# A change to a kernel

A Trainium2 kernel in raw Bass. Each change is traced through the code before it is run; then its result is given, and at the end why.

## The inputs

From the reference program:

~~~python
D_MODEL = 1024
BATCH = 1
SEQ = 256
DEPTH = 2
N_MIXERS = 2
N_RET_LAYERS = (DEPTH + 1) // 2
N_CONV_LAYERS = DEPTH // 2
RET_HEADS = D_MODEL // 256
RET_QK_DIM = D_MODEL // RET_HEADS
RET_V_DIM = 2 * D_MODEL // RET_HEADS
RET_CHUNK = 128
ROPE_BASE = 10000.0
CONV_WIDTH = 31
FF_DIM = 7 * D_MODEL // 2
N_EXPERTS = 8
TOP_K = 2
EPS = 1e-6
kernel_name = "hybrid_retention_conformer_moe"
_drawn_inputs = setup_inputs
def setup_inputs(seed: int = 0) -> dict:
    key = jax.random.key(seed)
    ks = jax.random.split(key, 20)
    f32 = jnp.float32
    D, F, E = D_MODEL, FF_DIM, N_EXPERTS
    ret_in = 2 * RET_HEADS * RET_QK_DIM + 2 * RET_HEADS * RET_V_DIM
    ret_v = RET_HEADS * RET_V_DIM
    def nrm(k, shape, fan_in):
        return jax.random.normal(k, shape, f32) * (fan_in ** -0.5)
    def gain(k, shape):
        return 1.0 + 0.02 * jax.random.normal(k, shape, f32)
    def bias(k, shape):
        return 0.02 * jax.random.normal(k, shape, f32)
    return {
        "x": jax.random.normal(ks[0], (BATCH, SEQ, D), f32),
        "positions": jnp.broadcast_to(jnp.arange(SEQ, dtype=jnp.int32)[None, :], (BATCH, SEQ)),
        "norm_mix_g": gain(ks[1], (DEPTH, D)),
        "norm_ffn_g": gain(ks[2], (DEPTH, D)),
        "final_norm_g": gain(ks[3], (D,)),
        "ret_w_in": nrm(ks[4], (N_RET_LAYERS, D, ret_in), D),
        "ret_w_out": nrm(ks[5], (N_RET_LAYERS, ret_v, D), ret_v),
        "conv_w_pw1": nrm(ks[6], (N_CONV_LAYERS, D, 2 * D), D),
        "conv_b_pw1": bias(ks[7], (N_CONV_LAYERS, 2 * D)),
        "conv_w_dw": nrm(ks[8], (N_CONV_LAYERS, CONV_WIDTH, D), CONV_WIDTH),
        "conv_b_dw": bias(ks[9], (N_CONV_LAYERS, D)),
        "conv_ln_g": gain(ks[10], (N_CONV_LAYERS, D)),
        "conv_ln_b": bias(ks[11], (N_CONV_LAYERS, D)),
        "conv_w_pw2": nrm(ks[12], (N_CONV_LAYERS, D, D), D),
        "conv_b_pw2": bias(ks[13], (N_CONV_LAYERS, D)),
        "ffn_w_gu": nrm(ks[14], (N_RET_LAYERS, D, 2 * F), D),
        "ffn_w_down": nrm(ks[15], (N_RET_LAYERS, F, D), F),
        "moe_w_router": nrm(ks[16], (N_CONV_LAYERS, D, E), D),
        "moe_w_gu": nrm(ks[17], (N_CONV_LAYERS, E, D, 2 * F), D),
        "moe_w_down": nrm(ks[18], (N_CONV_LAYERS, E, F, D), F),
    }
def setup_inputs(seed=0):
    import zlib
    import numpy as np
    out = dict(_drawn_inputs(seed))
    spreads = {}
    factors = {'final_norm_g': 9.07,
     'conv_b_pw1': 3.942,
     'conv_ln_g': 2.844,
     'conv_ln_b': 6.661,
     'conv_b_pw2': 4.827}
    for name, (base, spread) in spreads.items():
        noise = np.random.default_rng([zlib.crc32(name.encode()), seed]).standard_normal(out[name].shape)
        drawn = base * np.exp(spread * noise) if base else spread * noise
        out[name] = __import__('jax').numpy.asarray(drawn.astype(out[name].dtype))
    for name, factor in factors.items():
        out[name] = (out[name] * factor).astype(out[name].dtype)
    return out
~~~

## The kernel

This version passes the check below. Parts that the changes do not touch are left out, as marked.

~~~python
import numpy as np
import concourse.bass as bass
from concourse import mybir
from contextlib import ExitStack
SEQ, D, P = 256, 1024, 128
TILES = SEQ // P
HEADS, DQK, DV = 4, 256, 512
FF, NE = 3584, 8
TAPS = 31
EPS = 1e-6
BANK = 512
DC = D // P
RAW, SPLIT = 6, 3
BLK = 2048
# ... lines 15 to 20 left out
B_MOE = B_PW2 + 4
PAD = TAPS - 1
FULL, HALF_FULL = 1, 2
FEW, WIDE = 3, 4
MOE_BLOCKS = STEPS * STEP_BLOCKS
HALF = P // 2
# ... lines 27 to 33 left out
def trunk(nc, x, positions, norm_mix_g, norm_ffn_g, final_norm_g, ret_w_in, ret_w_out, conv_w_pw1,
# ... lines 35 to 39 left out
    with ctx:
        ctx.enter_context(nc.allow_non_contiguous_dma(reason="small vectors"))
        cursor = [(nc.sbuf_base + 63) // 64 * 64]
        def at(name, shape, dt, where=None):
            size = int(np.prod(shape[1:])) * 4
            off = cursor[0] if where is None else where
            if where is None:
                cursor[0] += (size + 63) // 64 * 64
            assert off + size <= nc.sbuf_usable_end, (name, off + size)
            return nc.alloc_sbuf_tensor_at(name, shape, dt, offset=off)
        raw = [at(f"raw{i}", [P, BLK], f32) for i in range(RAW)]
        whi = [at(f"whi{i}", [P, BLK], f32r) for i in range(SPLIT)]
        wlo = [at(f"wlo{i}", [P, BLK], f32r) for i in range(SPLIT)]
# ... lines 53 to 57 left out
        xh, xl, xmix = xx[:, :, :, 0:P], xx[:, :, :, P:2 * P], xx[:, :, :, HALF:HALF + P]
# ... lines 59 to 71 left out
        stage_at = cursor[0]
        o_at = stage_at
# ... lines 74 to 87 left out
        S = at("S", [P, 2, 384], f32, r_at + 8192)
# ... lines 89 to 95 left out
        hT = at("hT", [P, 4, TILES, 2 * P], f32r, stage_at)
        hTh, hTl, hTmix = hT[:, :, :, 0:P], hT[:, :, :, P:2 * P], hT[:, :, :, HALF:HALF + P]
        sgate = at("sgate", [P, TILES, BANK], f32, stage_at + 8192)
        hid = at("hid", [P, TILES, BANK], f32, stage_at + 12288)
# ... lines 100 to 105 stand in the diff
        sq = at("sq", [P, DC, SEQ], f32, conv_at + 8192)
        unread = at("unread", [P, TILES, D], f32, conv_at + 16384)
        unread3 = at("unread3", [P, TILES, D], f32, conv_at)
        uT = at("uT", [P, DC, PAD + SEQ], f32, conv_at + 16384)
        bias2 = at("bias2", [P, D], f32, conv_at + 16384 + 9152 + 8192)
        warm = lnv[:, 0, :]
        diag = at("diag", [P, 8, P], f32, stage_at + 8192)
# ... lines 113 to 118 left out
        ring = raw + spare
# ... lines 120 to 146 left out
        both = at("both", [P, TILES], f32, m_at + 21760)
# ... lines 148 to 162 left out
        X = [xx[:, :, 0, :], xx[:, :, 1, :], xb0, xb1]
        bank = [ctx.enter_context(nc.psum_tensor(f"bank{i}", [P, BANK], f32)) for i in range(8)]
        def sem(name):
            return ctx.enter_context(nc.semaphore(name))
        arrived = [sem(f"arrived{i}") for i in range(RAW)]
        spare_in = [sem(f"spare_in{i}") for i in range(len(spare))]
        hi_done = sem("hi_done")
        lo_done = sem("lo_done")
        pe_done = sem("pe_done")
# ... lines 172 to 238 left out
        xeh2_done = sem("xeh2_done")
        y2h_done = sem("y2h_done")
        y2l_done = sem("y2l_done")
# ... lines 242 to 247 stand in the diff
        fill_set = sem("fill_set")
        table_set = sem("table_set")
        address_done = sem("address_done")
# ... lines 251 to 308 left out
        def home(block, six=0):
            turn_of = block - B_MOE
            if not isinstance(six, int) or not 0 <= turn_of < MOE_BLOCKS:
                return block % RAW
            return FIRST_RING[turn_of % (len(ring) if turn_of < MOE_BLOCKS - RAW else MOE_BLOCKS - RAW)]
        def user_before(block):
            return max((b for b in range(block) if home(b) == home(block)), default=-1)
        def landings(block, six=0):
            place = home(block, six)
            split_in_two = sum(home(b) == place for b in range(B_PW1, min(B_PW2, block + 1)))
            if isinstance(six, int) and block < B_MOE + MOE_BLOCKS:
                return sum(home(b) == place for b in range(block + 1)) + split_in_two
            count = block // RAW + 1 + split_in_two
            if block >= B_MOE:
                first = range(B_MOE, B_MOE + MOE_BLOCKS)
                count += sum(home(b) == place for b in first) - sum(b % RAW == place for b in first)
            return count
        landed_in = arrived + spare_in
        PARTS = 3
# ... lines 328 to 333 stand in the diff
            return eng.value_load(plan[0:1, 0, bass.ds(e + 1, 1)], min_val=0, max_val=3)
        def need_before(eng, e):
            return eng.value_load(plan[0:1, 0, bass.ds(e, 1)], min_val=0, max_val=3)
        def wide_before(eng, e):
            return eng.value_load(plan[0:1, 1, bass.ds(e, 1)], min_val=0, max_val=4)
        block = ctx.enter_context(nc.Block())
        @block.sync
        def _(sp):
            for t in range(TILES):
                sp.dma_start(res[:, t, :], x[0, t * P:(t + 1) * P, :]).then_inc(L[f"x{t}"], 16)
            def load(base, src, six=0):
# ... lines 345 to 351 stand in the diff
                elif place == RAW + 2:
                    sp.wait_ge(lo_done, B_MOE + 1)
                elif place == RAW + 3:
                    sp.wait_ge(lgT_ps, TILES)
                dst = ring[place][:, :].rearrange("p (c n) -> p c n", c=src.shape[1])
                sp.dma_start(dst, src).then_inc(landed_in[place], 16)
# ... lines 358 to 361 left out
            for n in range(12):
                for half in range(2):
                    load(2 * n + half, cols(ret_w_in[0], half, n * BANK))
                if n == 0:
                    sp.dma_start(posi[:, :], positions[0].rearrange("(t p) -> p t", p=P)).then_inc(L["pos"], 16)
                    sp.dma_start(freq[:, :], c_freq.partition_broadcast(P)).then_inc(L["freq"], 16)
                    for i, w in enumerate((conv_b_dw, conv_ln_g, conv_ln_b)):
                        sp.dma_start(small[i * DC:(i + 1) * DC, :], w[0].rearrange("(c p) -> c p", p=P)).then_inc(L["small"], 16)
                    sp.dma_start(small[3 * DC:5 * DC, :], conv_b_pw1[0].rearrange("(c p) -> c p", p=P)).then_inc(L["small"], 16)
                    sp.dma_start(small[5 * DC:6 * DC, :], norm_ffn_g[1].rearrange("(c p) -> c p", p=P)).then_inc(L["small"], 16)
                    sp.dma_start(wdw[:, :, :], conv_w_dw[0].rearrange("k (c p) -> (k c) p", p=P)
# ... lines 373 to 388 left out
            for b in range(8):
                q, half = b // 2, b % 2
                sp.wait_ge(lo_done, B_PW1 + b - RAW + 1)
# ... lines 392 to 417 left out
            sp.wait_ge(order_done, 1)
# ... lines 419 to 452 left out
            for t in range(TILES):
                for h in range(2):
                    sp.wait_ge(z_done, 16 + 2 * t + h + 1)
                    cols = slice(h * BANK, (h + 1) * BANK)
                    sp.dma_start(out[0, t * P:(t + 1) * P, cols], z[:, t, cols]).then_inc(out_done, 16)
            sp.wait_ge(out_done, 64)
        @block.gpsimd
        def _(pool):
# ... lines 461 to 488 left out
            def build_onehot(dst, place):
                for h in range(2):
                    for n in range(2 * TILES):
                        at_ = n % 2 * P + h * HALF
                        last = nc.gpsimd.tensor_scalar(dst[:, n // 2, at_:at_ + HALF], iota[:, h * HALF:(h + 1) * HALF],
# ... lines 494 to 496 left out
                ins.then_inc(pool_seq, 1)
                pool.wait_ge(pool_seq, n)
            pool.wait_ge(fill_set, 1)
# ... lines 500 to 505 stand in the diff
                for t in range(TILES):
                    nc.gpsimd.indirect_dma_start(out=table, out_offset=bass.IndirectOffsetOnAxis(ap=address[:, k, t:t + 1], axis=0),
                                                 in_=token[:, t:t + 1], in_offset=None).then_inc(table_done, 16)
# ... lines 509 to 511 left out
            for h in range(2):
                nc.gpsimd.dma_start(flat[1][h * HALF:(h + 1) * HALF, :], by_slot[0:HALF, :]).then_inc(table_read, 16)
            pool.wait_ge(table_read, 48)
            own(nc.gpsimd.tensor_tensor(flat[1], flat[1], flat[0], ALU.subtract), 1)
# ... lines 516 to 541 left out
        @block.scalar
        def _(act):
# ... lines 544 to 559 left out
                    nc.scalar.activation(dst, res[:, t, :], ACT.Square, accum_out=ss[:, t:t + 1]).then_inc(ss_done, 1)
            def hi(base, six=0):
                base, six = absolute(base, six)
                place = home(base, six)
# ... lines 564 to 570 stand in the diff
                        act.wait_ge(zT_done, 4 * k + 2 * t + q + 1)
                        nc.scalar.activation(xh[:, 4 * q:4 * q + 4, t, :],
                                             bank[2 * t + q][:, :].rearrange("p (c n) -> p c n", c=4),
                                             ACT.Copy).then_inc(xh_done, 1)
# ... lines 575 to 581 left out
            def vg(n):
                act.wait_ge(pe_done, 2 * n + 2)
                if n == 4:
                    act.wait_ge(acc_free, 4)
                for t in range(TILES):
                    dst = (v if n < 8 else sg)[:, n % 4, t, :]
                    last = nc.scalar.activation(dst, bank[2 * (n % 3) + t][:, :], ACT.Copy if n < 8 else ACT.Silu)
                last.then_inc(acc_free, 1)
            for n in range(1, 12):
                hi(2 * n)
                hi(2 * n + 1)
                if n == 1:
                    act.wait_ge(small_ps, 1)
                    nc.scalar.activation(smallT[:, :], bank[4][:, 256:304], ACT.Copy).then_inc(small_sb, 1)
                    nc.scalar.activation(wdwT[:, :], bank[4][:, 0:248], ACT.Copy).then_inc(small_sb, 1)
# ... lines 597 to 604 left out
            for h in range(HEADS):
                act.wait_ge(qkT_done, 2 * h + 1)
                nc.scalar.activation(qT[:, 2 * h:2 * h + 2, :], bank[QKT[2 * h]][:, :].rearrange("p (c n) -> p c n", c=2),
                                     ACT.Copy).then_inc(qTc, 1)
# ... lines 609 to 614 left out
            def oTh_evac(h):
                for t in range(TILES):
                    act.wait_ge(oT_ps, 2 * h + t + 1)
                    nc.scalar.activation(oTh[:, 4 * h:4 * h + 4, t * P:(t + 1) * P],
                                         bank[6 + t][:, :].rearrange("p (c n) -> p c n", c=4), ACT.Copy).then_inc(oTh_done, 1)
# ... lines 620 to 641 left out
            def silu(s, before, tiles, scaled=False):
                act.wait_ge(pe_done, before)
# ... lines 644 to 692 left out
            def gate_sigmoid(q):
                act.wait_ge(pe_done, B_PW1 + 2 * q + 2)
# ... lines 695 to 733 left out
            for t in range(TILES):
                act.wait_ge(lnr_done, 1)
                nc.scalar.activation(diag[:, t, :], ident, ACT.Copy, scale=lnv[:, 1, t:t + 1]).then_inc(lnd_done, 1)
            for c in range(DC):
# ... lines 738 to 740 left out
                nc.scalar.activation(xh[:, c, :, :], y[:, c, :].rearrange("p (t n) -> p t n", t=TILES), ACT.Copy).then_inc(vh_done, 1)
# ... lines 742 to 744 left out
            for t in range(TILES):
# ... lines 746 to 748 left out
                nc.scalar.activation(hT32[:, 0:4, t * P:(t + 1) * P],
                                     bank[2 * t][:, :].rearrange("p (c n) -> p c n", c=4), ACT.Copy).then_inc(hT32_done, 1)
            squares(3, (1,))
            for t in range(TILES):
                act.wait_ge(lgT_ps, t + 1)
                nc.scalar.activation(lgT[:, t * P:(t + 1) * P], bank[4 + t][0:NE, 0:P], ACT.Copy).then_inc(lgT_done, 1)
            for t in range(TILES):
                act.wait_ge(z_done, 12 + 2 * t + 2)
                act.wait_ge(rstd_done, 6 + t + 1)
                nc.scalar.activation(z[:, t, :], z[:, t, :], ACT.Copy, scale=rstd[:, t:t + 1]).then_inc(zn_done, 1)
            hi(B_MOE + 2)
            nc.scalar.activation(identr[:, :], ident, ACT.Copy).then_inc(identr_done, 1)
# ... lines 761 to 766 left out
            def xh_gathered(e, banks=bank):
                for q in range(2):
                    act.wait_ge(gather_ps, 2 * e + q + 1)
                    nc.scalar.activation(xh[:, 4 * q:4 * q + 4, 0, :], banks[q][:, :].rearrange("p (c n) -> p c n", c=4),
                                         ACT.Copy).then_inc(xeh_done, 1)
# ... lines 772 to 777 left out
            def ohT_evac(e, tiles):
                act.wait_ge(ohT_ps, e + 1)
                nc.scalar.activation(onehotT[:, 0:tiles, :],
                                     bank[6][:, 0:tiles * SEQ].rearrange("p (s n) -> p s n", s=tiles),
                                     ACT.Copy).then_inc(ohT_done, 1)
            def y_hi(used):
                act.wait_ge(pe_done, used)
                for n in range(2):
                    nc.scalar.activation(yh[:, 0, n * BANK:(n + 1) * BANK], DOWN[0][n][:, :], ACT.Copy).then_inc(yh_done, 1)
            def y_hi2(used):
                act.wait_ge(pe_done, used)
# ... lines 789 to 817 left out
            def gate_out(s, before):
                act.wait_ge(pe_done, before)
                act.wait_ge(hid_done, 2 * s)
                act.wait_ge(hT_ps, 2 * s)
                nc.scalar.activation(gate_in, bank[0][:, :], ACT.Copy).then_inc(silu_done, 1)
            def up_out(before):
                act.wait_ge(pe_done, before)
                nc.scalar.activation(up_in, bank[2][:, :], ACT.Copy).then_inc(hid_done, 1)
# ... lines 826 to 829 left out
            def hidT_hi(s):
                act.wait_ge(hid_done, 2 * s)
                nc.scalar.activation(hT[:, :, 0, HALF:P], hidT, ACT.Copy).then_inc(hTh_done, 1)
# ... lines 833 to 858 left out
            def side_gates_out(before):
                act.wait_ge(pe_done, before)
                nc.scalar.activation(side_hid[:, 1, :], SIDE_BANKS[1][:, :], ACT.Copy).then_inc(gate1_out, 1)
# ... lines 862 to 924 left out
            def side_y_hi():
                act.wait_ge(side_done, 1)
                act.wait_ge(tile1_free, 2 * MAINS)
                for n in range(2):
                    nc.scalar.activation(yh[:, 0, n * BANK:(n + 1) * BANK], SIDE_DOWN[0][n][:, :], ACT.Copy).then_inc(yh_done, 1)
                nc.scalar.activation(yh[:, 1, :], acc[:, :], ACT.Copy).then_inc(side_yh_done, 1)
# ... lines 931 to 938 left out
                hidden_hi(s + STEPS, kind)
            def main_onehotT_out(i):
                act.wait_ge(ohT_ps, i + SOLO + 1)
# ... lines 942 to 948 stand in the diff
                for i in steps_of(part):
                    few_step(e, i)
                if part == PARTS - 1:
# ... lines 952 to 964 left out
            def solo_body(e, need):
                if isinstance(e, int):
                    for part in range(PARTS):
                        with act.If(need < 1):
                            part_few(e, part)
                        with act.Else():
                            with act.If(need > 1):
                                part_full(e, part, 2)
                            with act.Else():
# ... lines 974 to 1011 left out
            nc.scalar.activation(onehotT[:, 0, :], bank[5][:, 0:SEQ], ACT.Copy).then_inc(ohT_done, 1)
            act.wait_ge(side_ohT_ps, 1)
            nc.scalar.activation(side_onehotT[:, :, :], bank[4][:, :].rearrange("p (s n) -> p s n", s=2),
                                 ACT.Copy).then_inc(side_ohT_done, 1)
            act.wait_ge(side_gather_ps, 1)
            for q in range(4):
                for t, xb in enumerate((xb0, xb1)):
                    nc.scalar.activation(xb[:, 2 * q:2 * q + 2, 0:P], SIDE_ROWS[q][:, :, t, :],
                                         ACT.Copy).then_inc(side_xh_done, 1)
            with act.Fori(0, MAINS - 1) as i:
# ... lines 1022 to 1026 left out
                with act.Else():
                    main_round(i, FULL)
# ... lines 1029 to 1036 left out
                with act.Else():
                    next_main(i, FULL)
# ... lines 1039 to 1041 left out
            with act.Else():
                last_round(FULL)
            act.wait_ge(pe_done, B_MOE + MOE_BLOCKS * NE)
            for n in range(2):
                nc.scalar.activation(last_yh[:, n * BANK:(n + 1) * BANK], DOWN[0][n][:, :], ACT.Copy).then_inc(yh_done, 1)
            squares(4)
        @block.vector
        def _(dve):
            seq = [0]
            def own(ins):
                seq[0] += 1
                ins.then_inc(dve_seq, 1)
                dve.wait_ge(dve_seq, seq[0])
            def lo(base, six=0):
# ... lines 1056 to 1062 stand in the diff
            def normalise(k, t, halves=(0, 1)):
                dve.wait_ge(L[f"gain{k}"], 16)
                dve.wait_ge(rstd_done, 2 * k + t + 1)
                for h in halves:
# ... lines 1067 to 1075 left out
            def xl_evac(k, tiles=range(TILES)):
                for t in tiles:
                    for q in range(2):
                        dve.wait_ge(xh_done, 4 * k + 2 * t + q + 1)
                        nc.vector.tensor_tensor(xl[:, 4 * q:4 * q + 4, t, :],
                                                bank[2 * t + q][:, :].rearrange("p (c n) -> p c n", c=4),
                                                xh[:, 4 * q:4 * q + 4, t, :].bitcast(f32),
                                                ALU.subtract).then_inc(xl_done, 1)
# ... lines 1084 to 1119 left out
            def rope(n):
                dve.wait_ge(pe_done, 2 * n + 2)
# ... lines 1122 to 1156 left out
            def head(h):
# ... lines 1158 to 1166 left out
                for t in range(TILES):
                    m = 2 * h + t
                    nc.vector.scalar_tensor_tensor(o[:, h, t, :], bank[OB[h] + t][:, :], mv[:, m, 0:1], sg[:, h, t, :],
                                                   ALU.subtract, ALU.mult).then_inc(o_free, 1)
            def oTl_evac(h):
                for t in range(TILES):
                    dve.wait_ge(oTh_done, 2 * h + t + 1)
                    nc.vector.tensor_tensor(oTl[:, 4 * h:4 * h + 4, t * P:(t + 1) * P],
                                            bank[6 + t][:, :].rearrange("p (c n) -> p c n", c=4),
                                            oTh[:, 4 * h:4 * h + 4, t * P:(t + 1) * P].bitcast(f32),
                                            ALU.subtract).then_inc(oTl_done, 1)
# ... lines 1178 to 1196 left out
            def residual(n, used, banks=DOWN):
                for t in range(TILES):
                    if t == 0:
                        dve.wait_ge(half_down, n)
                    else:
                        dve.wait_ge(pe_done, used)
# ... lines 1203 to 1226 left out
            dve.wait_ge(pe_done, B_FFN)
# ... lines 1228 to 1233 left out
            def hidden_scaled(s, used):
                dve.wait_ge(pe_done, used)
# ... lines 1236 to 1240 left out
            def hidden(s, used, tiles):
                dve.wait_ge(pe_done, used)
# ... lines 1243 to 1259 left out
            def vl(c):
                dve.wait_ge(vh_done, c + 1)
                nc.vector.tensor_tensor(xl[:, c, :, :], y[:, c, :].rearrange("p (t n) -> p t n", t=TILES),
                                        xh[:, c, :, :].bitcast(f32), ALU.subtract).then_inc(vl_done, 1)
# ... lines 1264 to 1348 left out
            for c in range(DC):
                nc.vector.tensor_tensor(y[:, c, :], y[:, c, :], bank[0][:, 0:SEQ], ALU.subtract).then_inc(yc_done, 1)
# ... lines 1351 to 1372 left out
            dve.wait_ge(pe_done, B_MOE)
# ... lines 1374 to 1388 left out
            before = route[:, 0:64].rearrange("p (a b) -> p a b", a=NE)
# ... lines 1390 to 1440 left out
            def xl_gathered(e, banks=bank):
                for q in range(2):
                    dve.wait_ge(xeh_done, 2 * e + q + 1)
                    nc.vector.tensor_tensor(xl[:, 4 * q:4 * q + 4, 0, :], banks[q][:, :].rearrange("p (c n) -> p c n", c=4),
                                                   xh[:, 4 * q:4 * q + 4, 0, :].bitcast(f32), ALU.subtract).then_inc(xel_done, 1)
# ... lines 1446 to 1480 left out
            def later_plan():
                own(nc.vector.tensor_tensor(ahead, planf[:, 1, :].unsqueeze(1).to_broadcast([P, NE, NE]), before, ALU.mult))
                own(nc.vector.reduce_sum(planf[:, 5, :], ahead, AX.X))
# ... lines 1484 to 1487 left out
            def shares():
                dve.wait_ge(ex_done, 1)
                own(nc.vector.tensor_tensor(rk[:, 3, :, :], rk[:, 0, :, :], rk[:, 4, :, :], ALU.mult))
                own(nc.vector.reduce_sum(tot[:, 0:TILES], rk[:, 3, :, :], AX.X))
# ... lines 1492 to 1496 left out
            def xl_gathered2(n):
                dve.wait_ge(xeh2_done, n + 1)
                for q in range(2):
                    last = nc.vector.tensor_tensor(xl[:, 4 * q:4 * q + 4, 1, :],
# ... lines 1501 to 1506 stand in the diff
                    cols = slice(n * BANK, (n + 1) * BANK)
                    nc.vector.tensor_tensor(yl[:, 0, cols], DOWN[0][n][:, :], yh[:, 0, cols].bitcast(f32),
                                            ALU.subtract).then_inc(yl_done, 1)
            def y_lo2(n2):
                dve.wait_ge(y2h_done, n2 + 1)
                for n in range(2):
                    cols = slice(n * BANK, (n + 1) * BANK)
                    last = nc.vector.tensor_tensor(yl[:, 1, cols], DOWN[1][n][:, :], yh[:, 1, cols].bitcast(f32), ALU.subtract)
# ... lines 1515 to 1527 left out
            def expert_front(e, tiles):
                six, done = STEPS * e, STEPS * e + STEPS
                later = not isinstance(e, int)
# ... lines 1531 to 1556 left out
            def hidT_lo(s):
                dve.wait_ge(hTh_done, s)
                nc.vector.tensor_tensor(hT[:, :, 0, P:P + HALF], hidT, hT[:, :, 0, HALF:P].bitcast(f32),
                                        ALU.subtract).then_inc(hTl_done, 1)
# ... lines 1561 to 1590 left out
            def side_hidden(n, used):
                dve.wait_ge(pe_done, used)
# ... lines 1593 to 1659 left out
            def side_y_lo():
                for n in range(2):
                    dve.wait_ge(yh_done, 2 * SIDE + n + 1)
                    cols = slice(n * BANK, (n + 1) * BANK)
                    nc.vector.tensor_tensor(yl[:, 0, cols], SIDE_DOWN[0][n][:, :], yh[:, 0, cols].bitcast(f32),
                                            ALU.subtract).then_inc(yl_done, 1)
                dve.wait_ge(side_yh_done, 1)
                nc.vector.tensor_tensor(yl[:, 1, :], acc[:, :], yh[:, 1, :].bitcast(f32), ALU.subtract).then_inc(side_yl_done, 1)
# ... lines 1668 to 1676 left out
            def row_addresses():
                ranks = sorted4[:, 0:TILES, :]
                nc.vector.tensor_scalar(doubled[:, :, 0], sorted4[:, 2, :], HALF + 0.5, None, ALU.is_lt)
                nc.vector.tensor_scalar(doubled[:, :, 1], sorted4[:, 2, :], P + HALF + 0.5, None, ALU.is_lt)
                nc.vector.tensor_scalar(twice[:, :], iota[:, 0:NE], 2.0, 1.0, ALU.mult, ALU.add)
                nc.vector.reduce_sum(token[:, 2:3], earlier, AX.X)
# ... lines 1683 to 1686 left out
                nc.vector.reduce_max(cell[:, 0, :], mark[:, :, :], AX.X)
                own(nc.vector.reduce_sum(both[:, :], mark[:, :, :], AX.X))
                own(nc.vector.tensor_tensor(cell[:, 1, :], both[:, :], cell[:, 0, :], ALU.subtract))
                own(nc.vector.tensor_scalar(second[:, :, :], cell[:, :, :], 2.0 * NE * (P + 1) + 0.5, 1.0 - 2.0 * NE * P,
                                            ALU.is_gt, ALU.mult))
                for t in range(TILES):
                    nc.vector.tensor_scalar(token[:, t:t + 1], token[:, 2:3], -1.0, P * (t + 1) - 1.0, ALU.mult, ALU.add)
                nc.vector.scalar_tensor_tensor(address[:, :, :], cell[:, :, :], -2.0 * NE - 1, second[:, :, :], ALU.add,
# ... lines 1695 to 1701 stand in the diff
                if part == 0:
                    few_front(e)
                for i in steps_of(part):
# ... lines 1705 to 1719 left out
            def solo_body(e, need):
                if isinstance(e, int):
                    for part in range(PARTS):
                        with dve.If(need < 1):
                            part_few(e, part)
                        with dve.Else():
                            with dve.If(need > 1):
                                part_full(e, part, 2)
                            with dve.Else():
# ... lines 1729 to 1796 left out
            for n in range(2):
                dve.wait_ge(yh_done, 2 * NE + n + 1)
                cols = slice(n * BANK, (n + 1) * BANK)
                nc.vector.tensor_tensor(last_yl[:, cols], DOWN[0][n][:, :], last_yh[:, cols].bitcast(f32),
                                        ALU.subtract).then_inc(yl_done, 1)
# ... lines 1802 to 1812 left out
        def _(pe):
            def columns_hi(base, dst, half, t, kind):
                for c in range(4):
                    kc, wh = 4 * half + c, whi[base % SPLIT][:, c * BANK:(c + 1) * BANK]
                    if kind == HALF_FULL:
                        nc.tensor.matmul(dst[:, :], X[t][:, kc, HALF:HALF + P], wh, start=kc == 0, stop=False)
                    else:
                        nc.tensor.matmul(dst[:, :], X[t][:, kc, 0:P], wh, start=kc == 0, stop=False)
                        nc.tensor.matmul(dst[:, :], X[t][:, kc, P:2 * P], wh, start=False, stop=False)
            def columns_lo(base, dst, half, t, kind):
                for c in range(4):
                    kc, wl = 4 * half + c, wlo[base % SPLIT][:, c * BANK:(c + 1) * BANK]
                    both = X[t][:, kc, HALF:HALF + P] if kind == HALF_FULL else X[t][:, kc, 0:P]
                    last = nc.tensor.matmul(dst[:, :], both, wl, start=False, stop=kc == DC - 1)
                return last
            def columns(base, acc, half, ready=None, tiles=TILES, six=0):
                pe.wait_ge(hi_done, base + 1 + 6 * six)
                for t in range(tiles):
# ... lines 1831 to 1833 left out
                    if t == 0:
                        pe.wait_ge(lo_done, base + 1 + 6 * six)
                    last = columns_lo(base, acc[t], half, t, FULL)
                last.then_inc(pe_done, 1)
            def rows(base, ah, al, first_chunk, start, stop, six=0, banks=DOWN):
                pe.wait_ge(hi_done, base + 1 + 6 * six)
                slot_ = base % SPLIT
                for t in range(TILES):
# ... lines 1842 to 1847 left out
                    if t == 0:
                        pe.wait_ge(lo_done, base + 1 + 6 * six)
# ... lines 1850 to 1856 left out
                last.then_inc(pe_done, 1)
            def nothing(dst):
                return nc.tensor.matmul(dst[:, 0:4], zeros[:, 0:P], zeros[:, 0:4], start=False, stop=True)
            def block_columns(base, dst, half, t, kind, six):
                columns_hi(base, dst, half, t, kind)
                pe.wait_ge(lo_done, base + 1 + 6 * six)
                return columns_lo(base, dst, half, t, kind)
            def expert_gates(base, half, need, six):
                pe.wait_ge(hi_done, base + 1 + 6 * six)
                with pe.If(need < 1):
                    block_columns(base, bank[0], half, 0, HALF_FULL, six).then_inc(pe_done, 1)
                with pe.Else():
                    with pe.If(need > 1):
                        block_columns(base, bank[1], half, 1, FULL, six)
                    block_columns(base, bank[0], half, 0, FULL, six).then_inc(pe_done, 1)
            def expert_ups(base, half, need, six):
                pe.wait_ge(hi_done, base + 1 + 6 * six)
                with pe.If(need < 1):
                    block_columns(base, bank[2], half, 0, HALF_FULL, six).then_inc(pe_done, 1)
                with pe.Else():
                    with pe.If(need > 1):
                        with pe.If(need > 2):
                            block_columns(base, bank[3], half, 1, FULL, six)
                        with pe.Else():
                            block_columns(base, bank[3], half, 1, HALF_FULL, six)
                    block_columns(base, bank[2], half, 0, FULL, six).then_inc(pe_done, 1)
# ... lines 1883 to 1892 left out
            def rows_lo(base, first_chunk, stop, t, kind, down=DOWN, hid_T=hT):
                for c in range(2):
                    kc = first_chunk + c
                    for n in range(2):
                        wl, dst = wlo[base % SPLIT][:, c * D + n * BANK:c * D + (n + 1) * BANK], down[t][n][:, :]
                        both = hid_T[:, kc, t, HALF:HALF + P] if kind == HALF_FULL else hid_T[:, kc, t, 0:P]
                        last = nc.tensor.matmul(dst, both, wl, start=False, stop=stop and c == 1)
                return last
            def block_rows(base, first_chunk, stop, t, kind, six, down=DOWN, start=False, hid_T=hT):
                rows_hi(base, first_chunk, t, kind, down, start, hid_T)
                pe.wait_ge(lo_done, base + 1 + 6 * six)
                return rows_lo(base, first_chunk, stop, t, kind, down, hid_T)
            def expert_rows(base, first_chunk, stop, need, six):
                pe.wait_ge(hi_done, base + 1 + 6 * six)
                with pe.If(need < 1):
                    block_rows(base, first_chunk, stop, 0, HALF_FULL, six).then_inc(pe_done, 1)
                with pe.Else():
# ... lines 1910 to 1914 left out
                    block_rows(base, first_chunk, stop, 0, FULL, six).then_inc(pe_done, 1)
# ... lines 1916 to 2032 left out
            def hT_turn(s):
                pe.wait_ge(hid_done, 2 * s + 2)
                chunk_turn(0, FULL)
                chunk_turn(1, FULL).then_inc(hT_ps, 2)
# ... lines 2037 to 2045 left out
            def expert_turn(s, need):
# ... lines 2047 to 2049 left out
                with pe.Else():
# ... lines 2051 to 2056 left out
                    chunk_turn(0, FULL).then_inc(hT_ps, 2)
# ... lines 2058 to 2087 left out
            def channels(q, half):
                base = B_PW1 + 2 * q + half
                acc = [bank[pw1_bank(q) + m][:, 0:SEQ].rearrange("p (t n) -> p t n", t=TILES) for m in range(4)]
                pe.wait_ge(hi_done, base + 1)
# ... lines 2092 to 2103 left out
                pe.wait_ge(lo_done, base + 1)
# ... lines 2105 to 2108 left out
                last.then_inc(pe_done, 1)
# ... lines 2110 to 2147 left out
            for r in range(4):
                base = B_PW2 + r
                pe.wait_ge(hi_done, base + 1)
# ... lines 2151 to 2159 left out
                pe.wait_ge(lo_done, base + 1)
# ... lines 2161 to 2168 left out
                last.then_inc(pe_done, 1)
# ... lines 2170 to 2239 left out
            def scatter_before(e):
# ... lines 2241 to 2243 left out
                with pe.Else():
                    scatter(e, 1)
            def gates_first(tile, six):
                for half in range(2):
# ... lines 2248 to 2253 stand in the diff
                    base = B_MOE + half
                    pe.wait_ge(xel_done, 2 * e + half + 1)
                    pe.wait_ge(hi_done, base + 1 + 6 * six)
                    with pe.If(need < 1):
                        block_columns(base, bank[0], half, 0, HALF_FULL, six).then_inc(pe_done, 1)
                    with pe.Else():
                        with pe.If(need > 1):
                            block_columns(base, bank[0], half, 0, FULL, six)
                        with pe.Else():
                            block_columns(base, bank[0], half, 0, FULL, six).then_inc(pe_done, 1)
            def expert(e, need):
                six, done = STEPS * e, STEPS * e + STEPS
                pe.wait_ge(onehot_done, e + 1)
                with pe.If(need > 1):
# ... lines 2268 to 2270 left out
                    with pe.Else():
                        gather(1).then_inc(gather2_ps, 1)
                with pe.If(e > 0):
                    pe.wait_ge(yl_done, 2 * e + 1)
                    scatter_before(e)
                with pe.If(need > 1):
# ... lines 2277 to 2284 stand in the diff
                    onehot_turn(2).then_inc(ohT_ps, 1)
                with pe.Else():
                    onehot_turn(1).then_inc(ohT_ps, 1)
# ... lines 2288 to 2294 left out
                with pe.Fori(0, STEPS - 1) as i:
# ... lines 2296 to 2299 left out
                    expert_ups(B_MOE + 6, 0, need, six + i)
                    expert_ups(B_MOE + 7, 1, need, six + i)
# ... lines 2302 to 2323 left out
            def main_columns(base, dst, half, need, six):
                pe.wait_ge(hi_done, base + 1 + 6 * six)
                with pe.If(need < 1):
                    block_columns(base, dst, half, 0, HALF_FULL, six).then_inc(pe_done, 1)
                with pe.Else():
                    block_columns(base, dst, half, 0, FULL, six).then_inc(pe_done, 1)
# ... lines 2330 to 2336 left out
            def main_rows(base, first_chunk, stop, need, six):
                pe.wait_ge(hi_done, base + 1 + 6 * six)
                with pe.If(need < 1):
                    block_rows(base, first_chunk, stop, 0, HALF_FULL, six).then_inc(pe_done, 1)
                with pe.Else():
                    block_rows(base, first_chunk, stop, 0, FULL, six).then_inc(pe_done, 1)
            def main_turn(s, need):
# ... lines 2344 to 2346 left out
                with pe.Else():
                    pe.wait_ge(hid_done, 2 * s + 2)
                    chunk_turn(0, FULL).then_inc(hT_ps, 2)
# ... lines 2350 to 2358 left out
            def side_columns(base, half, need, six):
                pe.wait_ge(hi_done, base + 1 + 6 * six)
# ... lines 2361 to 2364 left out
                block_columns(base, SIDE_BANKS[0], half, 2, FULL, six).then_inc(pe_done, 1)
# ... lines 2366 to 2371 left out
            def side_turn(need, n):
# ... lines 2373 to 2377 left out
                chunk_turn(0, FULL, SIDE_BANKS, side_hid).then_inc(side_hT_ps, 1)
            def side_rows(base, r, need, six):
                pe.wait_ge(hi_done, base + 1 + 6 * six)
# ... lines 2381 to 2388 left out
                block_rows(base, 2 * r, False, 0, FULL, six, SIDE_DOWN, False, side_hT).then_inc(pe_done, 1)
# ... lines 2390 to 2420 left out
            def next_main(i, need):
# ... lines 2422 to 2429 left out
                pe.wait_ge(xel_done, 2 * e + 2)
# ... lines 2431 to 2444 left out
            pe.wait_ge(xel_done, 2 * SOLO + 2)
# ... lines 2446 to 2530 left out
~~~

## The check

Each version is built for the chip and then run in the instruction-level simulator with its race detector on. The run must end, and the outputs must be finite and agree with the reference within bounds. A version can fail by a data race, a semaphore race, a deadlock, NaN or inf, wrong values, a read of memory that it has not written, or a refusal by the build. The simulator fills memory that was never written with NaN and refuses most reads of bytes that still belong to an earlier tile.

## Change 1, to the kernel above

~~~diff
--- before.py
+++ after.py
@@ -100,6 +100,7 @@
         gate_in, up_in = sgate[:, 0, :], hid[:, 0, :]
         gateT = sgate[:, 1, 0:2 * P].rearrange("p (c n) -> p c n", c=4)
         hidT = hid[:, 1, 0:2 * P].rearrange("p (c n) -> p c n", c=4)
+        x32 = at("x32", [P, TILES, 4, P], f32, stage_at)
         conv_at = stage_at + 16384
         sig = at("sig", [P, 4, SEQ], f32, conv_at)
         y = at("y", [P, DC, SEQ], f32, z_at)
@@ -242,6 +243,8 @@
         onehot_done = sem("onehot_done")
         gather_ps = sem("gather_ps")
         xeh_done = sem("xeh_done")
+        x32_done = sem("x32_done")
+        x32b_done = sem("x32b_done")
         xel_done = sem("xel_done")
         xel2_done = sem("xel2_done")
         slots_done = sem("slots_done")
@@ -328,6 +331,9 @@
         def steps_of(part):
             each = (STEPS - 1) // PARTS
             return range(part * each, (part + 1) * each)
+        WHOLE = B_MOE + 3
+        def blocks_of(block):
+            return 2 if block == WHOLE + 1 else 1
         def absolute(block, six):
             return (block + 6 * six, 0) if isinstance(six, int) else (block, six)
         def need_of(eng, e):
@@ -345,7 +351,9 @@
                 base, six = absolute(base, six)
                 place = home(base, six)
                 before = user_before(base) if isinstance(six, int) and base < B_MOE + MOE_BLOCKS else base - RAW
-                if before >= 0:
+                if before == WHOLE:
+                    sp.wait_ge(pe_done, WHOLE + 1)
+                elif before >= 0:
                     sp.wait_ge(lo_done, before + 1 + 6 * six)
                 elif place == RAW:
                     sp.wait_ge(lnb_ps, 1)
@@ -500,6 +508,9 @@
             nc.gpsimd.dma_start(by_slot, fill[:, :]).then_inc(table_set, 16)
             nc.gpsimd.dma_start(z_rows[SEQ:SEQ + 1, :].rearrange("o (a n) -> (o a) n", a=2),
                                 zeros[0:2, :].bitcast(f32)).then_inc(table_set, 16)
+            pool.wait_ge(xel_done, 2)
+            nc.gpsimd.tensor_tensor(x32[:, 0, :, :], xh[:, 4:8, 0, :].bitcast(f32), xl[:, 4:8, 0, :].bitcast(f32),
+                                    ALU.add).then_inc(x32_done, 1)
             pool.wait_ge(table_set, 32)
             pool.wait_ge(address_done, 1)
             for k in range(2):
@@ -564,7 +575,8 @@
                 act.wait_ge(landed_in[place], 16 * landings(base, six) + 16 * six)
                 if base >= SPLIT:
                     act.wait_ge(pe_done, base - SPLIT + 1 + 6 * six)
-                nc.scalar.activation(whi[base % SPLIT][:, :], ring[place][:, :], ACT.Copy).then_inc(hi_done, 1)
+                nc.scalar.activation(whi[base % SPLIT][:, :], ring[place][:, :], ACT.Copy).then_inc(
+                    hi_done, blocks_of(base) if isinstance(six, int) else 1)
             def xh_evac(k, tiles=range(TILES)):
                 for t in tiles:
                     for q in range(2):
@@ -942,7 +954,6 @@
                 nc.scalar.activation(onehotT[:, 0, :], bank[3][:, 0:SEQ], ACT.Copy).then_inc(ohT_done, 1)
             xh_gathered(0)
             act.wait_ge(plan_done, 1)
-            hi(B_MOE + 3)
             def part_few(e, part):
                 if part == 0:
                     few_front(e)
@@ -1056,7 +1067,8 @@
                 base, six = absolute(base, six)
                 dve.wait_ge(hi_done, base + 1 + 6 * six)
                 nc.vector.tensor_tensor(wlo[base % SPLIT][:, :], ring[home(base, six)][:, :],
-                                        whi[base % SPLIT][:, :].bitcast(f32), ALU.subtract).then_inc(lo_done, 1)
+                                        whi[base % SPLIT][:, :].bitcast(f32), ALU.subtract).then_inc(
+                                            lo_done, blocks_of(base) if isinstance(six, int) else 1)
             def mean_square(k, t):
                 dve.wait_ge(ss_done, 2 * k + t + 1)
                 nc.vector.tensor_scalar(ms[:, t:t + 1], ss[:, t:t + 1], 1.0 / D, EPS, ALU.mult, ALU.add).then_inc(ms_done, 1)
@@ -1501,6 +1513,10 @@
                                                    bank[2 + q][:, :].rearrange("p (c n) -> p c n", c=4),
                                                    xh[:, 4 * q:4 * q + 4, 1, :].bitcast(f32), ALU.subtract)
                 last.then_inc(xel2_done, 1)
+                if isinstance(n, int):
+                    dve.wait_ge(xel2_done, 1)
+                    nc.vector.tensor_tensor(x32[:, 1, :, :], xh[:, 4:8, 1, :].bitcast(f32), xl[:, 4:8, 1, :].bitcast(f32),
+                                            ALU.add).then_inc(x32b_done, 1)
             def y_lo(e):
                 for n in range(2):
                     dve.wait_ge(yh_done, 2 * e + n + 1)
@@ -1695,7 +1711,6 @@
                                                ALU.add).then_inc(address_done, 1)
             later_slots()
             later_plan()
-            lo(B_MOE + 3)
             row_addresses()
             dve.wait_ge(plan_done, 1)
             def part_few(e, part):
@@ -2248,6 +2263,32 @@
                     columns_hi(B_MOE + half, bank[tile], half, tile, FULL)
                     last = columns_lo(B_MOE + half, bank[tile], half, tile, FULL)
                 return last
+            def ups_with_whole(dst, t, kind):
+                columns_hi(WHOLE - 1, dst, 0, t, kind)
+                wide = HALF if kind == HALF_FULL else P
+                for c in range(4):
+                    nc.tensor.matmul(dst[0:wide, :], x32[:, t, c, 0:wide], ring[home(WHOLE)][:, c * BANK:(c + 1) * BANK],
+                                     start=False, stop=False)
+                for c in range(4):
+                    both = X[t][:, c, HALF:HALF + P] if kind == HALF_FULL else X[t][:, c, 0:P]
+                    last = nc.tensor.matmul(dst[:, :], both, wlo[(WHOLE - 1) % SPLIT][:, c * BANK:(c + 1) * BANK],
+                                            start=False, stop=c == 3)
+                return last
+            def first_ups(need):
+                pe.wait_ge(hi_done, WHOLE)
+                pe.wait_ge(landed_in[home(WHOLE)], 16 * landings(WHOLE))
+                pe.wait_ge(x32_done, 1)
+                pe.wait_ge(lo_done, WHOLE)
+                with pe.If(need < 1):
+                    ups_with_whole(bank[2], 0, HALF_FULL).then_inc(pe_done, 2)
+                with pe.Else():
+                    with pe.If(need > 1):
+                        pe.wait_ge(x32b_done, 1)
+                        with pe.If(need > 2):
+                            ups_with_whole(bank[3], 1, FULL)
+                        with pe.Else():
+                            ups_with_whole(bank[3], 1, HALF_FULL)
+                    ups_with_whole(bank[2], 0, FULL).then_inc(pe_done, 2)
             def opening_gates(e, need):
                 six = STEPS * e
                 for half in range(2):
@@ -2277,8 +2318,11 @@
                     pe.wait_ge(xel2_done, wide_before(pe, e) + 1)
                     gates_first(1, six).then_inc(pe_done, 2)
                 pe.wait_ge(hTl_done, done)
-                expert_ups(B_MOE + 2, 0, need, six)
-                expert_ups(B_MOE + 3, 1, need, six)
+                with pe.If(e > 0):
+                    expert_ups(B_MOE + 2, 0, need, six)
+                    expert_ups(B_MOE + 3, 1, need, six)
+                with pe.Else():
+                    first_ups(need)
                 gate_turn(done, fold, need)
                 pe.wait_ge(res_done, 2 * e + 8)
                 with pe.If(need > 1):
~~~

### Trace

1. Hunks in order.
 - `x32`: [P, 2, 4, 128] f32, 4096 bytes per partition at `stage_at`, an alias of part of `hT`.
 - Semaphores `x32_done`, `x32b_done`.
 - `WHOLE = B_MOE + 3`; `blocks_of` gives 2 for `WHOLE + 1`.
 - SP `load`: a slot last used by `WHOLE` waits on `pe_done`.
 - Pool: one add into `x32[:, 0]`.
 - ACT `hi`, DVE `lo`: increments of 2 for block `B_MOE + 4` with integer `six`; `hi(B_MOE + 3)` and `lo(B_MOE + 3)` removed.
 - DVE `xl_gathered2`: an add into `x32[:, 1]`.
 - PE: `ups_with_whole`, `first_ups`; a branch on `e > 0`.

2. Split counters. After `hi(B_MOE + 2)`, `hi_done` is B_MOE+3. The next split is block B_MOE+4, and its +2 gives B_MOE+5. `lo` of that block waits `hi_done` at `base + 1` = B_MOE+5, which is met; its own +2 takes `lo_done` from B_MOE+3 to B_MOE+5. Block B_MOE+5 then sees ordinary numbers. With a register `six`, `isinstance(six, int)` is false and the increment stays 1, so later experts do not gain an extra count. Does `first_ups` see block B_MOE+2 ready? It waits `hi_done` and `lo_done` at `WHOLE` = B_MOE+3, exactly that.

3. Split slots. Block B_MOE+4 takes slot (B_MOE+1)%3 and waits `pe_done` at B_MOE+2, so both opening gate blocks are consumed. Block B_MOE+5 takes the slot of B_MOE+2 and waits B_MOE+3. `pe_done` goes from B_MOE+2 to B_MOE+4 on the last matmul of `first_ups`, after every read of `whi` and `wlo` of B_MOE+2. Block B_MOE+6 waits B_MOE+4 and is satisfied too. When `need > 1`, the opening tile-0 gates do not increment and `gates_first(1, six).then_inc(pe_done, 2)` supplies the two, so the start value is the same.

4. The raw weight read. PE waits `landed_in[home(WHOLE)]` at `16 * landings(WHOLE)`. Could a later DMA satisfy it? The next integer-indexed user of that slot has `before == WHOLE` and waits `pe_done` at B_MOE+4, after the matmuls. A previous landing cannot reach the count. The DMA page of the Trainium skill says only the full multiple of 16 means all data landed; this wait asks for it. PE matmuls complete in program order by the tensor-engine page, so the last matmul's increment covers the earlier raw reads.

5. The same line with a register `six`. There `before = base - RAW`, and `before == WHOLE` holds for `base = B_MOE + 9`. The new branch then waits a constant `WHOLE + 1`, without the `6 * six` that the old line had. PE's step loop uses `B_MOE + 6` and `B_MOE + 7` with `six + i`, so offsets above 5 exist on PE. Does SP call `load` with `B_MOE + 9` and a register? The expert loads lie in lines 392 to 417 and 419 to 452, which are left out. If so, that load could overwrite a slot ACT and DVE still read. The printed lines neither show nor exclude such a call; this remains open.

6. The x32 alias. `hT` is [P, 4, 2, 256] f32r, 2048 bytes per chunk. `x32` tile 0 is chunk 0, and tile 1 is chunk 1. Are the dense FFN's reads of `hT` finished at the Pool write? Pool waits `xel_done` at 2: DVE got there through `xeh_done`, ACT through `gather_ps`, and PE issued that gather after its earlier matmuls. So those reads are ordered. The first MoE write of `hT` needs the hidden value, which needs the up product and hence `pe_done` after `first_ups`, then a PE turn. That closes overwriting by `hT`. Further aliases in omitted allocation lines cannot be checked.

7. Sources of `x32`. `xh[:, 4:8, 0, :]` and `xl[:, 4:8, 0, :]` are [P, 4, 128], as is `x32[:, 0]`. `xeh_done` precedes each `xel_done`, and two of the latter cover chunks 0 to 7, so Pool reads written bytes. GpSimd touches SBUF only, which its page permits. Can expert 1's gather overwrite `xh` under Pool? PE waits `x32_done` in `first_ups`, and expert 0's later steps and the next gather follow on PE. Closed. For tile 1, DVE waits `xel2_done` at 1 before its dependent add, so the same-engine read after write that the vector page warns about is guarded; PE waits `x32b_done` before tile 1. The caller passing an integer `n` for expert 0 is in omitted lines.

8. Arithmetic, full case. Columns 0 to 511 of the model dimension get (xh + xl)·wh and xh·wl as before, with `kc == 0` starting the bank. Chunks 4 to 7 get `x32[:, t, c]` times raw columns `c * BANK`, the layout `load` writes for half 1. The last matmul has `stop=c == 3`. Bank width is 512 fp32, one bank. The raw product is at least as accurate as the split it replaces.

9. Arithmetic, few case. `X[t][:, kc, HALF:HALF + P]` puts xh slots 64 to 127 on output rows 0 to 63 and xl slots 0 to 63 on rows 64 to 127. The later fold adds them, which requires both slot halves to carry the same tokens. `x32[..., 0:64]` is xh + xl of slots 0 to 63, so writing rows 0 to 63 once gives the whole second-half sum after folding. Rows 64 to 127 keep only first-half terms, and nothing is counted twice. The starting matmul covered all 128 rows, so `start=False` on 64 rows adds on written bits.

10. Deadlock. `first_ups` needs blocks up to B_MOE+3, the splits of B_MOE+2, and the x32 adds. The SP wait on `pe_done` sits before a later reuse of the slot, so none of those loads stands behind it. Pool's new wait needs ACT's `xh_gathered(0)`, which precedes ACT's plan wait, and DVE's `xl_gathered(0)`, whose place is omitted. Pool's address work moves later; PE's opening gates need the same `xel_done` values and no address. No printed cycle appears.

11. Weighing. The riskiest new access is PE's direct read of the raw slot; for integer blocks it is closed by `sp.wait_ge(pe_done, WHOLE + 1)`. The counters, the alias and the folded sum agree. The open risk is that line when reached with a register `six`, which would be a data race in later experts. As the calls are not printed, the forecast is a pass with considerable doubt.

Verdict before the run: it passes the check (chance of passing: 60 in 100).

### Result

The version failed with a data race.

~~~text
RaceCondition: Single-core race (core 0)
WRITE(raw5_54) without proper synchronization with prior op READ(raw5_54) which is Activation instruction #407, but this WRITE is only synchronized with Activation instructions through #406. The current op is SDMA packets on HWDGE queue of SP (qSPDynamicHW) engines 0,1,2,3,4,5,6,7,8,9,10,11,12,13,14,15 (#155 on engine 0).
Prior Instruction I-2917 : ACT Activation wait:S[pe_done]>=R[Activation_tmp_2914] out=[dt.float32r@whi2_57_set:[[2048, 128], [1, 2048]]] in=[dt.float32@raw5_54_set:[[2048, 128], [1, 2048]], 0, 1, 0] func=ActivationFunctionType.Copy  update:S[hi_done]++1
Current Instruction I-542 :  SP DMACopy out=[dt.float32@raw5_54_set:[[2048, 128], [1024, 2], [1, 1024]], R64[SP_bcreg0_lo:SP_bcreg0_hi]] in=[dt.float32@in_moe_w_down_set:R[SP_tmp_540][[1024, 128], [131072, 2], [1, 1024]], R64[SP_bcreg0_lo:SP_bcreg0_hi]] queue=qSPDynamicHW mode=Copy oob_is_err=True cce_op=AluOpType.bypass single_packet=False ant_dge_precooked=True  update:S[arrived5]+=16
~~~

## Trying a fix

Step 5 names the fault. I-542 is a register-addressed `w_down` load into `raw5`, likely `B_MOE + 9`; its constant `pe_done` wait leaves ACT's read #407 uncovered, only #406 being covered. The branch must hold for integer `six` alone, so that register loads regain `lo_done` with `6 * six`.

~~~diff
--- before.py
+++ after.py
@@ -352,5 +352,5 @@
                 place = home(base, six)
                 before = user_before(base) if isinstance(six, int) and base < B_MOE + MOE_BLOCKS else base - RAW
-                if before == WHOLE:
+                if isinstance(six, int) and before == WHOLE:
                     sp.wait_ge(pe_done, WHOLE + 1)
                 elif before >= 0:
~~~

A register load again waits `lo_done` at `before + 1 + 6 * six`, which follows both ACT's and DVE's reads of the slot. The one integer reuse after `WHOLE` keeps its `pe_done` wait. The increments of 2 were already limited to integer `six`, so no count shifts. The race appeared in a register-addressed load, so expert 0 likely ran clean; a later hidden fault in omitted callers or a value bound remains the risk. Chance of passing: 88 in 100.

The patched version passed the check.

The run confirms the cause: the patch alters only register loads whose `before` equals `WHOLE`, that is `B_MOE + 9`, which the try could only call likely, and the race is gone. It cures the fault and gives up no part of the change: the integer reuse of the slot keeps its `pe_done` wait, and no other printed place needs mending. The patched version was not run on a chip.

## Why change 1 failed

The deciding rule comes from the code: a slot may be refilled only after its last reader's count, and in a register load that count must scale with `six`. Before the change `lo_done` gave that order for ACT too, because `lo` waits for `hi_done` before its own read of the slot. A chip would be exposed as well: by the Trainium skill's DMA page, DMA engines wait on no semaphore themselves, so the issuing wait is the guard.

The trace in hindsight. Step 5 found the branch and its consequence, then left it open because the calls are in lines left out; step 11 forecast a pass on that. Printed code already pointed to the call. `load` takes `base - RAW` as the predecessor when `six` is not an integer, and `landings` counts from `block // RAW + 1` in the same case; both paths handle a register `six`. PE's loop calls `expert_ups(B_MOE + 6, 0, need, six + i)` and `expert_ups(B_MOE + 7, 1, need, six + i)`. With six blocks a step, and offsets 0 to 3 used by the opening gates and ups, a loop body of offsets 4 to 9 is the natural reading, likely with row blocks at 8 and 9.

Step 4's closure through `before == WHOLE` covered integer blocks only. Step 10 found no cycle, which is no evidence about a wait that is too weak.

To carry over. When a special case on a block number is added to a function that is also called with a register step count, check whether the register path can produce the same number; there a constant wait replaces one that must scale with the step.
